# A change to a kernel

A Trainium2 kernel in raw Bass. Each change is traced through the code before it is run; then its result is given, and at the end why.

## The inputs

From the reference program:

~~~python
D_MODEL = 1024
BATCH = 1
SEQ = 128
DEPTH = 2
DEC_BATCH = 1
DEC_SEQ = 256
PAST_LEN = 128
GRID_W = 64
HEAD_DIM = 64
ROPE_BASE = 10000.0
QBLOCK = 128
A_HEADS = 8
A_KV_HEADS = 2
WINDOW = 128
B_HEADS = 8
B_DK = 64
B_DV = 64
RET_CHUNK = 128
C_HEADS = 16
NB_ROWS = 8
NB_COLS = 16
D_FF = 2816
N_EXPERTS = 8
TOP_K = 2
D_FF_EXPERT = 2816
N_EVEN = (DEPTH + 1) // 2
N_ODD = DEPTH // 2
EPS = 1e-6
NEG = -1e30
A_Q = A_HEADS * HEAD_DIM
A_KV = A_KV_HEADS * HEAD_DIM
B_QK = B_HEADS * B_DK
B_V = B_HEADS * B_DV
IN_EVEN = A_Q + 2 * A_KV + 2 * B_QK + 2 * B_V
MIX_EVEN = A_Q + B_V
C_W = C_HEADS * HEAD_DIM
kernel_name = 'hybrid_diffusion_prefix_step'
_drawn_inputs = setup_inputs
def setup_inputs(seed: int = 0) -> dict:
    key = jax.random.key(seed)
    ks = jax.random.split(key, 32)
    def nrm(i, shape, scale):
        return jax.random.normal(ks[i], shape, jnp.float32) * scale
    D = D_MODEL
    base = jnp.asarray(np.log(2.0 ** (5 + np.arange(B_HEADS)) - 1.0), jnp.float32)
    return {
        'x_prompt': nrm(0, (BATCH, SEQ, D), 1.0),
        'x_sample': nrm(1, (DEC_BATCH, DEC_SEQ, D), 1.0),
        'cache_a_k': nrm(2, (DEC_BATCH, N_EVEN, PAST_LEN, A_KV_HEADS, HEAD_DIM), 1.0),
        'cache_a_v': nrm(3, (DEC_BATCH, N_EVEN, PAST_LEN, A_KV_HEADS, HEAD_DIM), 1.0),
        'state_ret_fwd': nrm(4, (DEC_BATCH, N_EVEN, B_HEADS, B_DK, B_DV), 1.0),
        'state_ret_bwd': nrm(5, (DEC_BATCH, N_EVEN, B_HEADS, B_DK, B_DV), 1.0),
        'cache_c_k': nrm(6, (DEC_BATCH, N_ODD, PAST_LEN, C_HEADS, HEAD_DIM), 1.0),
        'cache_c_v': nrm(7, (DEC_BATCH, N_ODD, PAST_LEN, C_HEADS, HEAD_DIM), 1.0),
        'c': nrm(8, (DEC_BATCH, D), 1.0),
        'c_ctx': nrm(9, (D,), 1.0),
        'mod_w': nrm(10, (DEPTH, D, 6 * D), D ** -0.5),
        'mod_b': nrm(11, (DEPTH, 6 * D), 0.02),
        'norm1_g': 1.0 + nrm(12, (DEPTH, D), 0.02),
        'norm2_g': 1.0 + nrm(13, (DEPTH, D), 0.02),
        'final_g': 1.0 + nrm(14, (D,), 0.02),
        'ev_w_in': nrm(15, (N_EVEN, D, IN_EVEN), D ** -0.5),
        'ev_w_out': nrm(16, (N_EVEN, MIX_EVEN, D), MIX_EVEN ** -0.5),
        'ev_sink': nrm(17, (N_EVEN, A_HEADS), 0.5),
        'ev_ret_logit_fwd': base + nrm(18, (N_EVEN, B_HEADS), 0.1),
        'ev_ret_logit_bwd': base + nrm(19, (N_EVEN, B_HEADS), 0.1),
        'ev_ffn_w_gu': nrm(20, (N_EVEN, D, 2 * D_FF), D ** -0.5),
        'ev_ffn_w_down': nrm(21, (N_EVEN, D_FF, D), D_FF ** -0.5),
        'od_w_qkv': nrm(22, (N_ODD, D, 3 * C_W), D ** -0.5),
        'od_w_out': nrm(23, (N_ODD, C_W, D), C_W ** -0.5),
        'od_rpb': nrm(24, (N_ODD, C_HEADS, 2 * NB_ROWS - 1, 2 * NB_COLS - 1), 0.1),
        'od_w_router': nrm(25, (N_ODD, D, N_EXPERTS), D ** -0.5),
        'od_moe_w_gu': nrm(26, (N_ODD, N_EXPERTS, D, 2 * D_FF_EXPERT), D ** -0.5),
        'od_moe_w_down': nrm(27, (N_ODD, N_EXPERTS, D_FF_EXPERT, D), D_FF_EXPERT ** -0.5),
    }
def setup_inputs(seed=0):
    import zlib
    import numpy as np
    out = dict(_drawn_inputs(seed))
    spreads = {}
    factors = {'final_g': 7.888, 'ev_sink': 8.0, 'od_rpb': 3.055}
    for name, (base, spread) in spreads.items():
        noise = np.random.default_rng([zlib.crc32(name.encode()), seed]).standard_normal(out[name].shape)
        drawn = base * np.exp(spread * noise) if base else spread * noise
        out[name] = jnp.asarray(drawn.astype(out[name].dtype))
    for name, factor in factors.items():
        out[name] = (out[name] * factor).astype(out[name].dtype)
    return out
~~~

## The kernel

This version passes the check below. Parts that the changes do not touch are left out, as marked.

~~~python
from contextlib import ExitStack
import numpy as np
import concourse.bass as bass
from concourse import mybir
F32 = mybir.dt.float32
F32R = mybir.dt.float32r
I32 = mybir.dt.int32
U32 = mybir.dt.uint32
ALU = mybir.AluOpType
ACT = mybir.ActivationFunctionType
AX = mybir.AxisListType.X
P = 128
D = 1024
KD = D // P
T = 3
DH = 64
GRID_W = 64
# ... lines 18 to 20 left out
C_W = C_HEADS * DH
# ... lines 22 to 25 left out
FF = 2816
E = 8
# ... lines 28 to 32 left out
BLK = 1024
SB = 4
FS = 512
NS = -(-FF // FS)
FF_PH = []
for _s in range(NS):
    for _g in range(2):
        _n = min(FS, FF - _s * FS)
        _j = FF_PH[-1][2] + FF_PH[-1][3] if FF_PH else 0
        FF_PH.append((_s, _g, _j, KD * _n // BLK, _s * FS, _n))
GB = FF_PH[-1][2] + FF_PH[-1][3]
# ... lines 44 to 46 left out
OV = 32
CAP = P + OV
XT = 2
FAR = 1 << 20
# ... lines 51 to 66 left out
assert EB % RM == 0 and T * P - CAP <= XT * P
assert IN_EVEN % 512 == 256 and EB % RAW == 0 and EB % HL == 0 and (MOD_STEP * SB) % RAW == 0
PADW = 127
# ... lines 70 to 76 stand in the diff
    _at += _n
NCONST = _at
def constants():
    c = np.zeros((P, NCONST), np.float32)
    def put(name, a):
        o, n = CONSTS[name]
        c[:, o:o + n] = np.asarray(a, np.float64).reshape(P, n)
    i = np.arange(P)
    put("ident", np.eye(P))
    put("ones", np.ones((P, P)))
# ... lines 87 to 92 stand in the diff
        for r in rows:
            sel[:, r, m] = 1
    put("sel", sel.reshape(P, 4 * P))
    nf = DH // 4
    inv = 10000.0 ** (-np.arange(nf, dtype=np.float32) / np.float32(nf))
    t = np.arange(2 * P)
    ang = np.stack([(t // GRID_W)[:, None] * inv, (t % GRID_W)[:, None] * inv], 1).astype(np.float32)
    cos, sin = np.cos(ang), np.sin(ang)
    put("ropec", np.concatenate([cos, cos], -1).reshape(2, P, DH).transpose(1, 0, 2))
    put("ropes", np.concatenate([-sin, sin], -1).reshape(2, P, DH).transpose(1, 0, 2))
    m0 = np.zeros((P, 2, 3 * P))
    m0[:, 0, 2 * P:] = np.where(i[None, :] + P - i[:, None] <= P, 0, NEG)
# ... lines 105 to 111 left out
    put("decay_at", np.tile(np.concatenate([i + 1, P - i]), (P, 1)))
    put("kcol", np.stack([P - 1 - i, i], 1))
    cq = i % GRID_W
    ck = np.arange(GRID_W)
    start = np.clip(cq - NB_COLS // 2, 0, GRID_W - NB_COLS)
    ok = (ck[None] >= start[:, None]) & (ck[None] < start[:, None] + NB_COLS)
    put("cmask", np.where(ok, 0, NEG))
    return c
def build(nc, a, outs):
    (x_prompt, x_sample, cache_a_k, cache_a_v, st_f, st_b, cache_c_k, cache_c_v, c_in, c_ctx, mod_w, mod_b,
     norm1_g, norm2_g, final_g, w_in, w_out0, sink, lg_f, lg_b, w_gu, w_down, w_qkv, w_out1, rpb, w_router,
     moe_gu, moe_down, const) = a
# ... lines 124 to 129 stand in the diff
            return ctx.enter_context(nc.semaphore(name))
        top = [0]
        def sb(name, shape, dt=F32, at=None):
            n = 4 * int(np.prod(shape[1:]))
            n = (n + 31) // 32 * 32
            o = top[0] if at is None else at
            h = nc.alloc_sbuf_tensor_at(name, shape, dt, offset=o)
            if at is None:
                top[0] = o + n
            return h
# ... lines 140 to 158 left out
        orow = sb("orow", [P, 2, T], U32)
# ... lines 160 to 171 left out
        oF = sb("oF", [P, DB, OV])
        oT = sb("oT", [P, KD, OV])
        eg = sb("eg", [P, FS])
        og = sb("og", [P, P])
        y_hi_t = sb("y_hi_t", [P, D], F32R)
        y_lo_t = sb("y_lo_t", [P, D], F32R)
        yo = sb("yo", [P, 2 * P])
# ... lines 179 to 184 stand in the diff
        top[0] = act_at + 12 * 1024
        wr = sb("wr", [P, KD, E])
        wr_hi = sb("wr_hi", [P, KD, E], F32R)
        wr_lo = sb("wr_lo", [P, KD, E], F32R)
        logits = sb("logits", [P, T, E])
        best = sb("best", [P, T, 8])
        best_i = sb("best_i", [P, T, 8], U32)
# ... lines 192 to 224 left out
        more = sb("more", [P, NCONST - CONSTS["ropec"][0]])
# ... lines 226 to 259 left out
        cm = sb("cm", [P, GRID_W])
        assert max(ff_top, top0, top[0], moe_top) <= nc.sbuf_usable_end, (ff_top, top0, top[0], nc.sbuf_usable_end)
        ps = ctx.enter_context(nc.psum_tensor("ps", [P, 8, 512], F32))
        def cst(name):
            o, n = CONSTS[name]
            base = CONSTS["ropec"][0]
            return keep[:, o:o + n] if o < base else more[:, o - base:o - base + n]
        ident = cst("ident")
        cs_by_k = cs4[:, 0:4 * KD].rearrange("p (k c) -> p k c", c=4)
        w_loaded = [sem(f"w_loaded{i}") for i in range(RAW)]
        hi_done = sem("hi_done")
        lo_done = sem("lo_done")
# ... lines 272 to 278 stand in the diff
        mg_v = sem("mg_v")
# ... lines 280 to 295 left out
        h_rows = sem("h_rows")
# ... lines 297 to 318 left out
        at_zs = sem("at_zs")
# ... lines 320 to 326 stand in the diff
        kdup_v = sem("kdup_v")
# ... lines 328 to 340 left out
        mix_done = sem("mix_done")
# ... lines 342 to 348 stand in the diff
        c1_in = sem("c1_in")
# ... lines 350 to 359 left out
        e_gu = sem("e_gu")
# ... lines 361 to 366 stand in the diff
        yo_out = sem("yo_out")
# ... lines 368 to 371 left out
        x_ga = sem("x_ga")
# ... lines 373 to 396 left out
        oh_v = sem("oh_v")
# ... lines 398 to 400 left out
        oht_ps = sem("oht_ps")
        oht_ev = sem("oht_ev")
# ... lines 403 to 481 left out
        TURN[GB + 3] = NS - 1
        def turned_at(b, nt):
            return [(TURN[b], t) for t in range(min(nt, 2)) if b in TURN] + \
                   [(TURN[b - 1], 2) for _ in range(nt - 2) if b - 1 in TURN]
# ... lines 486 to 494 stand in the diff
        block = ctx.enter_context(nc.Block())
        @block.sync
        def _(sp):
            def load(b, src):
                sp.wait_ge(lo_done, b + 1)
                view = rawb[:, slot_r(b), :]
                if len(src.shape) == 3:
                    view = view.rearrange("p (k n) -> p k n", n=src.shape[2])
                sp.dma_start(view, src).then_inc(w_loaded[slot_r(b)], 16)
# ... lines 504 to 506 left out
            def load_chunks(ch, w):
                for bs, o, n in ch:
                    rows = BLK // n
# ... lines 510 to 513 left out
            def load_ff(b0, gu, down):
                guv = kn(gu)
                for s, g, j, k, o, n in FF_PH:
                    rows = BLK // n
# ... lines 518 to 522 left out
            with sp.Fori(0, MOD_CH // MOD_STEP) as it:
                for c in range(MOD_STEP):
                    for i in range(SB):
# ... lines 526 to 528 left out
                        sp.dma_start(rawb[:, j % RAW, :].rearrange("p (k n) -> p k n", n=512),
                                     mw[:, 2 * i:2 * i + 2, bass.ds(col, 512)]).then_inc(w_loaded[j % RAW], 16)
# ... lines 531 to 540 left out
            with sp.Fori(0, E) as e:
                gu = kn(moe_gu[0, bass.ds(e, 1)].rearrange("e d n -> (e d) n"))
                down = moe_down[0, bass.ds(e, 1)].rearrange("e d n -> (e d) n")
                for s, g, j0, nb, o, n in FF_PH:
                    rows = BLK // n
# ... lines 546 to 550 left out
                for j in range(DB):
                    sp.wait_ge(m_free, e * EB + (GB + j + 1))
                    sp.dma_start(moe_raw(GB + j), down[j * P:(j + 1) * P, :]).then_inc(m_ld[(GB + j) % RM], 16)
        @block.gpsimd
        def _(pool):
            pool.dma_start(crow[0:8, :], c_ctx.rearrange("(k p) -> k p", p=P)).then_inc(crow_in, 16)
            pool.dma_start(crow[8:16, :], c_in[0].rearrange("(k p) -> k p", p=P)).then_inc(crow_in, 16)
            nkeep = CONSTS["ropec"][0]
            pool.dma_start(keep[:, :], const[:, 0:nkeep]).then_inc(keep_in, 16)
# ... lines 560 to 562 left out
            o1 = CONSTS["ones"][0]
            pool.wait_ge(mr_z, 1)
# ... lines 565 to 571 stand in the diff
            for d, src in enumerate((lg_f, lg_b)):
                pool.dma_start(lg[:, 1 + d, :], src[0].partition_broadcast(P)).then_inc(lg_in, 16)
                for u in range(2):
                    pool.dma_start(lg[DH * u:DH * (u + 1), 0, 4 * d:4 * d + 4],
                                   src[0].rearrange("(i u) -> u i", u=2)[u].partition_broadcast(DH),
                                   allow_slow_non_contiguous=True).then_inc(lg_in, 16)
# ... lines 578 to 584 stand in the diff
            pool.dma_start(padded.rearrange("(h r) c -> h r c", r=DR)[:, :, 48:48 + 2 * NB_COLS - 1],
                           rpb[0][:, NB_ROWS - 4:NB_ROWS + 3, :]).then_inc(pad_in, 16)
            def norm_rows(n):
# ... lines 588 to 592 left out
                for q in range(3):
                    c0 = lay * 6 * D + (3 * half + q) * D
                    pool.dma_start(mrow[32 * q + 4:32 * q + 5, :], mod_b[lay:lay + 1, c0 - lay * 6 * D:c0 - lay * 6 * D + D])\
# ... lines 596 to 603 left out
            def norm_mods(n):
                for q in range(3):
                    c0 = (n // 2) * 6 * D + (3 * (n % 2) + q) * D
                    pool.dma_start(mrow[32 * q:32 * q + 4, :], mods[:, c0:c0 + D]).then_inc(m_in, 16)
# ... lines 608 to 630 left out
            pool.wait_ge(x_upd, 12)
# ... lines 632 to 642 stand in the diff
                for qt in range(2):
                    for rq in range(2):
                        for u in range(2):
                            row = (2 * i + u) * DR + 3 - (2 * qt + rq)
                            src = bass.AP(padded.tensor, row * PADW, [[1, GRID_W], [PADW, 4], [1, GRID_W]])
                            pool.dma_start(bmr[GRID_W * rq:GRID_W * (rq + 1), i % 2, 2 * qt + u, :, :], src)\
                                .then_inc(bm_in[i % 2], 16)
            bias_load(0)
            for i in range(8):
# ... lines 652 to 656 left out
                v = bm[:, i % 2, :, :, P:].rearrange("p a b (k c) -> p (a b) k c", c=GRID_W)
                m = cm[:, :].unsqueeze(1).unsqueeze(1).to_broadcast([P, 4, 4, GRID_W])
                nc.gpsimd.tensor_tensor(v, bmr[:, i % 2, :, :, ::-1], m, ALU.add).then_inc(bm_ok, 1)
# ... lines 660 to 662 left out
            pool.wait_ge(stored, 16 * 8)
# ... lines 664 to 673 stand in the diff
                                   yo[g * OV:(g + 1) * OV, :]).then_inc(yo_out, 16)
            pool.wait_ge(yo_out, 64 * E)
            pool.wait_ge(routed, 2)
            for c in range(2):
                for t in range(T):
                    pool.indirect_dma_start(oy[:, c, t, :], None, over,
                                            bass.IndirectOffsetOnAxis(ap=orow[:, c, t:t + 1], axis=0),
                                            bounds_check=E * OV - 1, oob_is_err=False).then_inc(oy_in, 16)
            for t in range(T):
                pool.wait_ge(h_rows, 13 + t)
# ... lines 684 to 687 left out
        def _(pe):
# ... lines 689 to 720 left out
            def norm(n, turn):
                norm_bc(n)
                turn_in(turn, lambda t, k: h[:, t, k * P:(k + 1) * P], lambda t: pe.wait_ge(h_rows, T * n + t + 1))
# ... lines 724 to 738 left out
            def dense(ch, base, gates=None, before_last=None):
                for c, (bs, o, n) in enumerate(ch):
# ... lines 741 to 744 left out
                    rows = BLK // n
                    for i, b in enumerate(bs):
                        pe.wait_ge(lo_done, b + 1 + RAW)
                        for kk in range(rows):
                            k = i * rows + kk
                            for t in range(T):
# ... lines 751 to 753 left out
                                mm = mm3(ps[:, idx % 6, 0:n], hT_hi[:, k, t * P:(t + 1) * P],
                                         hT_lo[:, k, t * P:(t + 1) * P], wblk(whi, b, n)[:, kk, :],
                                         wblk(wlo, b, n)[:, kk, :], k == 0, k == KD - 1)
# ... lines 757 to 759 left out
            def prep(lay, i):
                p0, proj = (4, proj1) if lay else (0, proj0)
# ... lines 762 to 768 stand in the diff
                        pe.wait_ge(at_kT, ki)
                    for c in range(4):
                        if lay == 0:
                            src = kdup[:, c, P * ki:P * (ki + 1)]
                        else:
                            src = (ck1[:, P * i:P * (i + 1)], proj[:, 1, C_W + P * i:C_W + P * (i + 1)],
                                   proj[:, 2, C_W + P * i:C_W + P * (i + 1)],
                                   proj[:, 0, C_W + P * i:C_W + P * (i + 1)])[c]
                        mm = nc.tensor.transpose(ps[:, kb, c * P:(c + 1) * P], src, ident)
# ... lines 778 to 909 left out
            def feed(nt, b0):
# ... lines 911 to 923 left out
                for s, g, j, nb, o, n in FF_PH:
                    rows = BLK // n
# ... lines 926 to 938 left out
                for j in range(DB):
                    begin(GB + j)
                    w_hi, w_lo = (wblk(w, b0 + GB + j, 512) for w in (whi, wlo))
                    for t in range(nt):
                        if j == 0:
                            pe.wait_ge(sg_a, T * NS)
                            if t:
                                pe.wait_ge(gu_v, T * (NS - 1) + 2 * t - 1)
                        if j % 4 == 0:
                            pe.wait_ge(ft_lo, T * (j // 4) + t + 1)
                        for half in range(2):
                            mm = mm3(ps[:, 2 * t + half, :], fT_hi[:, j, t * P:(t + 1) * P],
# ... lines 951 to 968 stand in the diff
                yc = slice(512 * half, 512 * (half + 1))
                nc.tensor.matmul(o, ohT[:, m * P:(m + 1) * P], y_hi_t[:, yc], start=True, stop=False)
                return nc.tensor.matmul(o, ohT[:, m * P:(m + 1) * P], y_lo_t[:, yc], start=False, stop=True)
            def scatter_last(e, i, within=True):
                if i == 0:
                    pe.wait_ge(y_lo, e + 1)
                if i == 4 and within:
                    pe.wait_ge(e_flo, e * NS + 1)
                if isinstance(e, int) or i > 1:
                    pe.wait_ge(sc_v, e * 6 + max(i - 1, 0))
# ... lines 979 to 985 stand in the diff
                pe.wait_ge(ga_lo, e * 2 + 2)
                def turn(s):
                    pe.wait_ge(e_gu, e * NS + (s + 1))
                    if s < 2:
                        pe.wait_ge(sc_v, e * 6 + 3 * (s + 1))
                    else:
                        pe.wait_ge(e_flo, e * NS + (s - 1))
                    for c in range(WIDTH[s] // P):
                        mm = nc.tensor.transpose(ps[:, 6 + s % 2, c * P:(c + 1) * P], eg[:, c * P:(c + 1) * P], ident)
                    if more:
                        if s:
                            pe.wait_ge(e_fhi, e * NS + s)
                        mm = nc.tensor.transpose(ps[:, 3, P:2 * P], og[:, :], ident)
                    mm.then_inc(e_ft, 1)
                def begin(b):
# ... lines 1001 to 1013 stand in the diff
                    pe.wait_ge(lo_done, e * EB + (B_MOE + b + 1 + RAW))
                for s, g, j0, nb, o, n in FF_PH:
                    rows = BLK // n
                    for i in range(nb):
                        b = j0 + i
                        begin(b)
                        for kk in range(rows):
                            k = i * rows + kk
                            if k == 0 and s:
                                pe.wait_ge(e_gu if g else e_sg, e * NS + s)
                            mm = mm3(ps[:, g, 0:n], eT_hi[:, k, :], eT_lo[:, k, :], moe_cols(whi, b, n)[:, kk, :],
                                     moe_cols(wlo, b, n)[:, kk, :], k == 0, k == KD - 1,
                                     None if more or kk else m_free)
                        mm.then_inc(pe_used, 1)
                    if more:
# ... lines 1029 to 1031 left out
                        if g and s:
                            pe.wait_ge(e_fhi, e * NS + s)
# ... lines 1034 to 1040 left out
                for j in range(DB):
                    b = GB + j
                    begin(b)
                    if j == 0:
                        pe.wait_ge(e_sg, e * NS + NS)
                    if j % 4 == 0:
                        pe.wait_ge(e_flo, e * NS + (j // 4 + 1))
                    w_hi, w_lo = (moe_cols(w, b, 512) for w in (whi, wlo))
                    for half in range(2):
                        mm = mm3(ps[:, 4 + half, :], eF_hi[:, j, :], eF_lo[:, j, :], w_hi[:, half, :], w_lo[:, half, :],
                                 j == 0, j == DB - 1, None if more or half else m_free)
                    mm.then_inc(pe_used, 1)
                    if more and (j % 4 == 3 or j == DB - 1):
                        for jj in range(j // 4 * 4, j + 1):
                            for q in range(4):
                                mm = nc.tensor.matmul(ps[q * OV:(q + 1) * OV, 2, 0:2 * P], oF[:, jj, :],
                                                      moe_raw(GB + jj)[:, q * 2 * P:(q + 1) * 2 * P], start=(jj == 0),
                                                      stop=(jj == DB - 1))
                        mm.then_inc(m_free, j % 4 + 1)
            def extra(e, p):
                def at(n, v):
                    return e * (XT * n) + p * n + v
# ... lines 1063 to 1069 stand in the diff
                pe.wait_ge(x_glo, at(2, 2))
                pe.wait_ge(x_otv, at(1, 1))
                for s, g, j0, nb, o, n in FF_PH:
                    rows = BLK // n
                    for i in range(nb):
                        b = j0 + i
                        pe.wait_ge(x_lo, at(EB, b + 1 + RAW))
                        for kk in range(rows):
                            k = i * rows + kk
# ... lines 1079 to 1082 left out
                    if g:
                        pe.wait_ge(x_gu, at(NS, s + 1))
# ... lines 1085 to 1087 left out
                        pe.wait_ge(x_flo, at(NS, s + 1))
# ... lines 1089 to 1103 left out
            nc.tensor.transpose(ps[:, 6, 0:16], crow[:, :], ident[0:16, 0:16]).then_inc(cc_t, 1)
            pe.wait_ge(cs_lo, 1)
            with pe.Fori(0, MOD_CH // MOD_STEP) as it:
                for c in range(MOD_STEP):
                    for i in range(SB):
# ... lines 1109 to 1112 left out
                        for kk in range(2):
# ... lines 1114 to 1116 left out
                            mm = nc.tensor.matmul(ps[:, c, :], cs4[:, 4 * k:4 * k + P], wblk(wlo, j, 512)[:, kk, :],
                                                  start=False, stop=(k == KD - 1))
# ... lines 1119 to 1123 left out
            dense(IN_CH, 0, 1)
# ... lines 1125 to 1131 stand in the diff
                    proj0[:, t, O_QR + P * (k - 4):O_QR + P * (k - 3)], lambda t: pe.wait_ge(mix_done, t + 1))
# ... lines 1133 to 1145 left out
            for t in range(T):
                for k in range(KD):
                    mm = mm3(ps[:, t, 0:E], hT_hi[:, k, t * P:(t + 1) * P], hT_lo[:, k, t * P:(t + 1) * P],
                             wr_hi[:, k, :], wr_lo[:, k, :], k == 0, k == KD - 1)
# ... lines 1150 to 1152 left out
            for t in range(T):
                for m in range(t + 1):
                    mm = nc.tensor.matmul(ps[:, 3 + t, 0:E], cst("before") if m == t else cst("ones"), msk[:, m, :],
                                          start=(m == 0), stop=(m == t))
            for m in range(T):
                mm = nc.tensor.matmul(ps[:, 6, 0:E], cst("ones"), msk[:, m, :], start=(m == 0), stop=(m == T - 1))
# ... lines 1159 to 1164 stand in the diff
                n_tok = pe.value_load(counts[0:1, bass.ds(e, 1)], min_val=0, max_val=T * P)
# ... lines 1166 to 1173 left out
            with pe.If(most < CAP + 1):
                pe.nop()
# ... lines 1176 to 1188 left out
        def _(act):
# ... lines 1190 to 1348 left out
            def expert(e):
# ... lines 1350 to 1358 left out
                for b in range(EB):
                    conv(e * EB + b + HL)
                    if b in TURN:
                        s, n = TURN[b], WIDTH[TURN[b]]
                        act.wait_ge(e_ft, e * NS + s + 1)
# ... lines 1364 to 1376 left out
                    if b == OH_TURN:
                        act.wait_ge(oht_ps, e + 1)
                        nc.scalar.activation(ohT[:, :], ps[:, 6, 0:T * P], ACT.Copy).then_inc(oht_ev, 1)
# ... lines 1380 to 1382 left out
            def extra(e, p):
# ... lines 1384 to 1399 left out
                for half in range(2):
                    act.wait_ge(x_ga, at(2, half + 1))
# ... lines 1402 to 1411 left out
                for s, g, j0, nb, o, n in FF_PH:
# ... lines 1413 to 1417 left out
                    else:
                        act.wait_ge(x_ft, at(NS, s + 1))
# ... lines 1420 to 1502 left out
        def _(dve):
# ... lines 1504 to 1511 left out
            def norm_rows(n):
                dve.wait_ge(nsq, T * (n + 1))
                nc.vector.tensor_scalar(st[:, 3:6], st[:, 0:3], 1.0 / D, EPS, ALU.mult, ALU.add).then_inc(nms, 1)
# ... lines 1515 to 1518 left out
                for t in range(T):
# ... lines 1520 to 1525 left out
                    if n == 4:
                        ins.then_inc(h_rows, 1)
                        continue
                    chain(ins)
                    nc.vector.tensor_tensor(h[:, t, :], h[:, t, :], ps[:, 4 * kind + 2:4 * kind + 4, :]
                                            .rearrange("p a n -> p (a n)"), ALU.add).then_inc(h_rows, 1)
# ... lines 1532 to 1556 left out
            def add_to_x(t, cols, src):
                chain(nc.vector.tensor_tensor(tmp_w[:, t, cols], src, gate[:, min(t, 1), cols], ALU.mult))
# ... lines 1559 to 1566 stand in the diff
                if c == 1:
                    dve.wait_ge(tb_a, 1)
                    chain(nc.vector.tensor_tensor(logd[:, :, :], logd[:, :, :], lgt[:, :, :], ALU.subtract))
                    for d in range(2):
                        ins = nc.vector.tensor_scalar(kdec[:, d, :], logd[:, 1 + d, :], cst("kcol")[:, d:d + 1], None,
# ... lines 1572 to 1577 left out
                if c == 4:
# ... lines 1579 to 1581 left out
                    for z, (d, t) in enumerate(((0, 0), (0, 1), (1, 0), (1, 2))):
                        nc.vector.tensor_tensor(kd[:, z, :].rearrange("p (n d) -> p n d", d=DH),
                                                proj0[:, t, O_KR:O_VR].rearrange("p (n d) -> p n d", d=DH),
# ... lines 1585 to 1591 stand in the diff
                    return cst(name).unsqueeze(1).to_broadcast([P, h1 - h0, P])
                chain(nc.vector.tensor_tensor(dm[:, h0:h1, :], dm[:, h0:h1, :], over_heads("is_ahead"), ALU.mult))
                chain(nc.vector.tensor_tensor(dm2[:, h0:h1, :], dm2[:, h0:h1, :], over_heads("is_behind"), ALU.mult))
                chain(nc.vector.tensor_tensor(dm[:, h0:h1, :], dm[:, h0:h1, :], dm2[:, h0:h1, :], ALU.add))
            def rotary(t):
# ... lines 1597 to 1599 left out
                cos = cst("ropec").rearrange("p (t d) -> p t d", t=2)[:, t - 1].unsqueeze(1).to_broadcast([P, nh, DH])
# ... lines 1601 to 1603 left out
                s4 = cst("ropes").rearrange("p (t a b) -> p t a b", t=2, a=4)[:, t - 1]
                for q in range(2):
                    sn = s4[:, q::2, :].unsqueeze(1).to_broadcast([P, nh, 2, DH // 4])
                    chain(nc.vector.tensor_tensor(r4[:, :, q::2, :], v4[:, :, 1 - q::2, :], sn, ALU.mult))
# ... lines 1608 to 1614 stand in the diff
                                          s3.unsqueeze(2).to_broadcast([P, 2, 2, DH])).then_inc(kdup_v, 1)
            def attention(lay):
                npair, u0, m0 = (4, 0, 0) if lay == 0 else (8, 24, 12)
                proj = proj0 if lay == 0 else proj1
                def scaled(n):
# ... lines 1620 to 1628 left out
                    else:
# ... lines 1630 to 1633 left out
                        nc.vector.scalar_tensor_tensor(out=s_sc[:, g % 2, :], in0=ps[:, g % 2, 0:w], scalar=SCALE,
                                                       in1=mask, op0=ALU.mult, op1=ALU.add).then_inc(at_sc, 1)
# ... lines 1636 to 1643 left out
                    if lay == 0 and u == 1:
                        dve.wait_ge(at_m, g + 1)
                        nc.vector.tensor_tensor(a_es[:, m % 3, :], a_neg[:, m % 3, :], sinks[:, 0, 2 * i:2 * i + 2],
                                                ALU.add).then_inc(at_zs, 1)
# ... lines 1648 to 1661 left out
                for n in range(N + 3):
# ... lines 1663 to 1667 left out
                        group_norm(n)
# ... lines 1669 to 1675 stand in the diff
                                              .to_broadcast([P, 8, DH]), ALU.mult))
                dve.wait_ge(u_ps, 4)
                for d, z in ((0, 1), (1, 3)):
                    nc.vector.tensor_tensor(SS[:, d, :, :], SS[:, d, :, :],
                                            ps[:, 4 + z, 0:4 * DH].rearrange("p (a b) -> p a b", b=DH), ALU.add).then_inc(ss_v, 1)
# ... lines 1681 to 1707 left out
            def group_norm(n):
# ... lines 1709 to 1712 left out
                elif n < 2 * T:
                    dve.wait_ge(gn_q, n - T + 1)
                    nc.vector.tensor_reduce(gst[:, 1, n - T, :], heads(gn2[:, n - T, :]), AX, ALU.add).then_inc(gn_q, 1)
# ... lines 1716 to 1749 left out
            def one_hot(e):
# ... lines 1751 to 1756 stand in the diff
                nc.vector.tensor_tensor(eT_lo[sl], ps[:, 6 + half, :].rearrange("p (k n) -> p k n", n=P),
                                        eT_hi[sl].bitcast(F32), ALU.subtract).then_inc(ga_lo, 1)
            def scattered(e, i):
# ... lines 1760 to 1762 left out
                nc.vector.scalar_tensor_tensor(out=acc[:, m, cols], in0=ps[:, 6 + half, :], scalar=comb[:, m, e:e + 1],
                                               in1=acc[:, m, cols], op0=ALU.mult, op1=ALU.add).then_inc(sc_v, 1)
# ... lines 1765 to 1768 left out
            def expert(e):
# ... lines 1770 to 1773 left out
                for b in range(EB):
                    conv(e * EB + b + HL)
                    if b in TURN:
                        s, n = TURN[b], WIDTH[TURN[b]]
                        dve.wait_ge(e_fhi, e * NS + s + 1)
                        nc.vector.tensor_tensor(eF_lo[:, 4 * s:4 * s + n // P, :],
                                                ps[:, 6 + s % 2, 0:n].rearrange("p (c m) -> p c m", m=P),
                                                eF_hi[:, 4 * s:4 * s + n // P, :].bitcast(F32), ALU.subtract).then_inc(e_flo, 1)
                    if b in U_END:
                        s, n = U_END[b], WIDTH[U_END[b]]
                        dve.wait_ge(pe_used, B_MOE + e * EB + b + HL)
                        dve.wait_ge(e_sg, e * NS + s + 1)
# ... lines 1786 to 1789 left out
                        split_y(e)
# ... lines 1791 to 1798 stand in the diff
            def extra(e, p):
# ... lines 1800 to 1802 left out
                for m in range(T):
                    ins = nc.vector.tensor_scalar(oh[:, m, 0:P], cst("slots")[:, 0:P], xpos[:, m:m + 1], None, ALU.is_equal)
                ins.then_inc(x_oh, 1)
                dve.wait_ge(x_oh, at(1, 1))
                nc.vector.tensor_scalar(xpos[:, :], xpos[:, :], -1.0 * P, None, ALU.add).then_inc(x_xp, 1)
# ... lines 1808 to 1816 left out
                for s, g, j0, nb, o, n in FF_PH:
                    for b in range(j0, j0 + nb):
                        conv(b)
                    if g:
                        dve.wait_ge(x_pe, at(EB, j0 + nb + HL))
                        dve.wait_ge(x_sg, at(NS, s + 1))
                        nc.vector.tensor_tensor(eg[:, 0:n], eg[:, 0:n], ps[:, 1, 0:n], ALU.mult).then_inc(x_gu, 1)
                        dve.wait_ge(x_fhi, at(NS, s + 1))
# ... lines 1825 to 1832 left out
                for i in range(6):
# ... lines 1834 to 1836 left out
                    nc.vector.scalar_tensor_tensor(out=acc[:, m, cols], in0=ps[:, 6 + half, :],
                                                   scalar=comb[:, m, bass.ds(e + 1, 1)], in1=acc[:, m, cols],
                                                   op0=ALU.mult, op1=ALU.add).then_inc(x_scv, 1)
            def route():
# ... lines 1841 to 1850 left out
                    chain(nc.vector.tensor_scalar(m1[:, t, :], cst("experts"), best_f[:, t, 0:1], None, ALU.is_equal))
                    chain(nc.vector.tensor_scalar(m2[:, t, :], cst("experts"), best_f[:, t, 1:2], None, ALU.is_equal))
                nc.vector.tensor_tensor(msk[:, :, :], m1[:, :, :], m2[:, :, :], ALU.add).then_inc(rt_v, 1)
# ... lines 1854 to 1875 left out
            def over_rows():
# ... lines 1877 to 1889 left out
                nc.vector.tensor_scalar(orow[:, :, :], orf[:, :, :], 1.0 * FAR, None, ALU.add).then_inc(routed, 1)
# ... lines 1891 to 1941 left out
            norm(3, 5)
# ... lines 1943 to 1948 stand in the diff
                ahead_moe[0] += 1
# ... lines 1950 to 1958 left out
            with dve.If(most < CAP + 1):
                dve.nop()
            with dve.Else():
                with dve.Fori(0, E) as e:
# ... lines 1963 to 1968 left out
                    with dve.Else():
                        nc.vector.tensor_scalar(xpos[:, :], posm[:, :, bass.ds(e, 1)].rearrange("p t o -> p (t o)"), -1.0 * CAP,
                                                None, ALU.add).then_inc(x_xp, 1)
# ... lines 1972 to 1977 left out
            for t in range(T):
# ... lines 1979 to 1982 left out
                nc.vector.tensor_tensor(x[:, t, :], x[:, t, :], acc[:, t, :], ALU.add).then_inc(x_upd, 1)
# ... lines 1984 to 2000 left out
        args.append(nc.dram_tensor(name, a.shape, mybir.dt.from_np(a.dtype), kind="ExternalInput").ap())
# ... lines 2002 to 2005 left out
~~~

## The check

Each version is built for the chip and then run in the instruction-level simulator with its race detector on. The run must end, and the outputs must be finite and agree with the reference within bounds. A version can fail by a data race, a semaphore race, a deadlock, NaN or inf, wrong values, a read of memory that it has not written, or a refusal by the build. The simulator fills memory that was never written with NaN and refuses most reads of bytes that still belong to an earlier tile.

## Change 1, to the kernel above

~~~diff
--- before.py
+++ after.py
@@ -70,7 +70,7 @@
 DR = 7
 CONSTS = {}
 _at = 0
-for _name, _n in (("ident", P), ("ones", P), ("before", P), ("slots", CAP), ("experts", E), ("orow", E), ("sel", 4 * P),
+for _name, _n in (("ident", P), ("ones", P), ("before", P), ("slots", CAP), ("experts", E), ("orow", E), ("tok", T), ("sel", 4 * P),
                   ("ropec", 2 * DH), ("ropes", 2 * DH), ("mask0", 2 * 3 * P), ("ahead", P), ("behind", P),
                   ("is_ahead", P), ("is_behind", P), ("decay_at", 2 * P), ("kcol", 2), ("cmask", GRID_W)):
     CONSTS[_name] = (_at, _n)
@@ -87,6 +87,7 @@
     put("before", i[:, None] < i[None, :])
     put("slots", np.tile(np.arange(CAP), (P, 1)))
     put("experts", np.tile(np.arange(E), (P, 1)))
+    put("tok", (np.arange(T)[None, :] * P + i[:, None]) - FAR)
     put("orow", np.tile(np.arange(E) * OV - P - FAR, (P, 1)))
     sel = np.zeros((4, 32, 4, P))
     for m, rows in enumerate(((0, 2, 4), (1, 3, 4), (0, 2, 4, 5), (1, 3, 4, 5))):
@@ -124,6 +125,7 @@
     y_prompt, y_sample, new_a_k, new_a_v, new_f, new_b, new_c_k, new_c_v = outs
     mods = nc.dram_tensor("mods_scratch", [4, 2 * MOD_CH * 512], F32).ap()
     over = nc.dram_tensor("over_scratch", [E * OV, D], F32).ap()
+    rows = nc.dram_tensor("rows_scratch", [T * P, D], F32).ap()
     padded = nc.dram_tensor("rpb_scratch", [C_HEADS * DR, PADW], F32).ap()
     with ExitStack() as ctx:
         def sem(name):
@@ -179,6 +181,9 @@
         oh = sb("oh", [P, T, CAP])
         ohT = sb("ohT", [P, T * P], F32R)
         xpos = sb("xpos", [P, T])
+        gidx = sb("gidx", [P, 2], U32)
+        hg = sb("hg", [P, D])
+        hgo = sb("hgo", [P, D])
         oy = sb("oy", [P, 2, T, D], at=top[0])
         rawx = sb("rawx", [P, RM - RAW, BLK])
         moe_top = top[0] + 4 * BLK
@@ -272,7 +277,6 @@
         pe_used = sem("pe_used")
         x_in = sem("x_in")
         keep_in = sem("keep_in")
-        more_in = sem("more_in")
         crow_in = sem("crow_in")
         g_in = sem("g_in")
         m_in = sem("m_in")
@@ -320,7 +324,6 @@
         at_done = sem("at_done")
         kv_in = sem("kv_in")
         lg_in = sem("lg_in")
-        s0_in = sem("s0_in")
         tb_a = sem("tb_a")
         tb_v = sem("tb_v")
         kd_v = sem("kd_v")
@@ -342,7 +345,6 @@
         pad_z = sem("pad_z")
         pad_in = sem("pad_in")
         pad_out = sem("pad_out")
-        cm_in = sem("cm_in")
         bm_z = sem("bm_z")
         bm_in = [sem("bm_in0"), sem("bm_in1")]
         bm_ok = sem("bm_ok")
@@ -361,6 +363,12 @@
         e_ft = sem("e_ft")
         e_fhi = sem("e_fhi")
         e_flo = sem("e_flo")
+        row_out = sem("row_out")
+        hg_z = sem("hg_z")
+        gi_ps = sem("gi_ps")
+        gi_v = sem("gi_v")
+        hg_in = sem("hg_in")
+        hgo_in = sem("hgo_in")
         go_ps = sem("go_ps")
         go_ev = sem("go_ev")
         yo_ev = sem("yo_ev")
@@ -486,9 +494,10 @@
         WIDTH = {ph[0]: ph[5] for ph in FF_PH}
         Y_LAST = 1
         SCATTER = {b: i for i, b in enumerate((4, 6, 8, 13, 15, 17))}
-        OH_TURN = GB + 5
-        ONE_HOT = GB + 10
-        GATHER = {GB + 12: 0, GB + 14: 1}
+        OH_TURN = GB + 1
+        ONE_HOT = GB + 2
+        INDEX = GB + 5
+        GATHER = {GB + 13: 0, GB + 15: 1}
         GROUPS = {n: min(4, n // P) for n in WIDTH.values()}
         GN_ROOT = 12
         GM_DONE = [0, T * len(IN_CH)]
@@ -565,7 +574,7 @@
             for q in range(3):
                 pool.dma_start(mrow[32 * q + 5:32 * q + 6, :].rearrange("p (a b) -> p a b", b=P),
                                const[0:8, o1:o1 + P].unsqueeze(0)).then_inc(ones_in, 16)
-            pool.dma_start(more[:, :], const[:, nkeep:NCONST]).then_inc(more_in, 16)
+            pool.dma_start(more[:, :], const[:, nkeep:NCONST]).then_inc(kv_in, 16)
             pool.dma_start(ck0[:, :], cache_a_k[0, 0].rearrange("t h d -> t (h d)")).then_inc(kv_in, 16)
             pool.dma_start(cv0[:, :], cache_a_v[0, 0].rearrange("t h d -> t (h d)")).then_inc(kv_in, 16)
             pool.dma_start(sinks[:, 0, :], sink[0].partition_broadcast(P)).then_inc(kv_in, 16)
@@ -578,7 +587,7 @@
             for d, src in enumerate((st_f, st_b)):
                 for u in range(2):
                     pool.dma_start(S0[DH * u:DH * (u + 1), d, :, :],
-                                   src[0, 0].rearrange("(i u) k v -> u k i v", u=2)[u]).then_inc(s0_in, 16)
+                                   src[0, 0].rearrange("(i u) k v -> u k i v", u=2)[u]).then_inc(lg_in, 16)
             pool.wait_ge(pad_z, 1)
             pool.dma_start(padded, padrow[:, :]).then_inc(pad_out, 16)
             pool.wait_ge(pad_out, 16)
@@ -632,11 +641,11 @@
             pool.dma_start(ck1[:, :], cache_c_k[0, 0].rearrange("t h d -> t (h d)")).then_inc(c1_in, 16)
             pool.dma_start(cv1[:, :], cache_c_v[0, 0].rearrange("t h d -> t (h d)")).then_inc(c1_in, 16)
             oc = CONSTS["cmask"][0]
-            pool.dma_start(cm[:, :], const[:, oc:oc + GRID_W]).then_inc(cm_in, 16)
+            pool.dma_start(cm[:, :], const[:, oc:oc + GRID_W]).then_inc(c1_in, 16)
             for r in range(2):
                 nc.gpsimd.memset(bm[:, r, :, :, 0:P], 0.0).then_inc(bm_z, 1)
             pool.wait_ge(pad_in, 16)
-            pool.wait_ge(cm_in, 16)
+            pool.wait_ge(c1_in, 48)
             def bias_load(i):
                 if i >= 2:
                     pool.wait_ge(bm_ok, i - 1)
@@ -664,10 +673,25 @@
             pool.wait_ge(x_upd, 18)
             pool.dma_start(wr[:, :, :], kn(w_router[0]), allow_slow_non_contiguous=True).then_inc(wr_in, 16)
             pool.wait_ge(gate_ps, 4)
+            nc.gpsimd.memset(hg[:, :], 0.0)
+            nc.gpsimd.memset(hgo[:, :], 0.0).then_inc(hg_z, 1)
+            for t in range(T):
+                pool.wait_ge(h_rows, 10 + t)
+                pool.dma_start(rows[t * P:(t + 1) * P, :], h[:, t, :]).then_inc(row_out, 16)
             nc.gpsimd.memset(acc[:, :, :], 0.0).then_inc(acc_z, 1)
-            pool.wait_ge(h_rows, 12)
             pool.dma_start(gbc[:, :], final_g.partition_broadcast(P)).then_inc(g_in, 16)
+            def gather_rows(e):
+                pool.wait_ge(gi_v, e + 1)
+                pool.indirect_dma_start(hg[:, :], None, rows, bass.IndirectOffsetOnAxis(ap=gidx[:, 0:1], axis=0),
+                                        bounds_check=T * P - 1, oob_is_err=False).then_inc(hg_in, 16)
+                pool.indirect_dma_start(hgo[0:OV, :], None, rows, bass.IndirectOffsetOnAxis(ap=gidx[0:OV, 1:2], axis=0),
+                                        bounds_check=T * P - 1, oob_is_err=False).then_inc(hgo_in, 16)
+            pool.wait_ge(hg_z, 1)
+            pool.wait_ge(row_out, 48)
+            gather_rows(0)
             for e in range(E):
+                if e < E - 1:
+                    gather_rows(e + 1)
                 pool.wait_ge(yo_ev, e + 2)
                 for g in range(4):
                     pool.dma_start(over[e * OV:(e + 1) * OV, g * 2 * P:(g + 1) * 2 * P],
@@ -762,7 +786,7 @@
                 kb, qb = (6, 7) if lay and i == 0 else (4, 5)
                 if lay and i == 0:
                     pe.wait_ge(gm_ev, GM_DONE[1] + 3 * T)
-                    pe.wait_ge(c1_in, 32)
+                    pe.wait_ge(c1_in, 48)
                 if lay == 1 or i % 2 == 0:
                     ki = i // 2 if lay == 0 else 2 + i
                     if ki:
@@ -951,18 +975,28 @@
                                      fT_lo[:, j, t * P:(t + 1) * P], w_hi[:, half, :], w_lo[:, half, :],
                                      j == 0, j == DB - 1)
                     mm.then_inc(pe_used, 1)
+            def index():
+                for w, c in ((P, 0), (OV, 1)):
+                    for m in range(T):
+                        mm = nc.tensor.matmul(ps[0:w, 6, c:c + 1], oh[:, m, P * c:P * c + w], cst("tok")[:, m:m + 1],
+                                              start=(m == 0), stop=(m == T - 1))
+                return mm
             def gather(half):
+                for c in range(4):
+                    k = 4 * half + c
+                    mm = nc.tensor.transpose(ps[:, 6 + half, c * P:(c + 1) * P], hg[:, k * P:(k + 1) * P], ident)
+                return mm
+            def gather_over():
+                for k in range(KD):
+                    mm = nc.tensor.transpose(ps[:, 3, 2 * P + k * OV:2 * P + (k + 1) * OV], hgo[0:OV, k * P:(k + 1) * P],
+                                             ident[0:OV, 0:OV])
+                return mm
+            def gather_all(half):
                 for c in range(4):
                     k = 4 * half + c
                     for m in range(T):
                         mm = nc.tensor.matmul(ps[:, 6 + half, c * P:(c + 1) * P], h[:, m, k * P:(k + 1) * P],
                                               oh[:, m, 0:P], start=(m == 0), stop=(m == T - 1))
-                return mm
-            def gather_over():
-                for k in range(KD):
-                    for m in range(T):
-                        mm = nc.tensor.matmul(ps[:, 3, 2 * P + k * OV:2 * P + (k + 1) * OV], h[:, m, k * P:(k + 1) * P],
-                                              oh[:, m, P:CAP], start=(m == 0), stop=(m == T - 1))
                 return mm
             def scatter(m, half):
                 o = ps[:, 6 + half, :]
@@ -979,7 +1013,8 @@
                 scatter(i // 2, i % 2).then_inc(sc_ps, 1)
             def expert(e, more):
                 if more:
-                    pe.wait_ge(oh_v, e + 1)
+                    pe.wait_ge(hgo_in, e * 16 + 16)
+                    pe.nop()
                     gather_over().then_inc(go_ps, 1)
                 else:
                     pe.sem_inc(go_ps, 1)
@@ -1001,13 +1036,20 @@
                     if b in SCATTER:
                         scatter_last(e, SCATTER[b])
                     if b == OH_TURN:
-                        pe.wait_ge(e_flo, e * NS + NS)
+                        pe.wait_ge(e_flo, e * NS + NS - 1)
                         for m in range(T):
                             mm = nc.tensor.transpose(ps[:, 6, m * P:(m + 1) * P], oh[:, m, 0:P], ident)
                         mm.then_inc(oht_ps, 1)
-                    if b in GATHER:
+                    if b == INDEX:
                         pe.wait_ge(oht_ev, e + 1)
                         pe.wait_ge(oh_v, e + 2)
+                        index().then_inc(gi_ps, 1)
+                    if b in GATHER:
+                        if not GATHER[b]:
+                            pe.wait_ge(gi_v, e + 2)
+                            pe.wait_ge(hg_in, e * 16 + 32)
+                        else:
+                            pe.wait_ge(e_flo, e * NS + NS)
                         gather(GATHER[b]).then_inc(ga_ps, 1)
                     if b in TURN:
                         turn(TURN[b])
@@ -1063,7 +1105,7 @@
                 pe.wait_ge(x_scv, at(6, 1))
                 pe.wait_ge(x_oh, at(1, 1))
                 for half in range(2):
-                    gather(half).then_inc(x_ga, 1)
+                    gather_all(half).then_inc(x_ga, 1)
                 for m in range(T):
                     mm = nc.tensor.transpose(ps[:, 0, m * P:(m + 1) * P], oh[:, m, 0:P], ident)
                 mm.then_inc(x_ot, 1)
@@ -1125,7 +1167,7 @@
             retention()
             pe.wait_ge(rope_done, 2)
             pe.wait_ge(kdup_v, 4)
-            pe.wait_ge(kv_in, 48)
+            pe.wait_ge(kv_in, 64)
             attention(0)
             pe.wait_ge(at_done, 12)
             turn_in(1, lambda t, k: proj0[:, t, P * k:P * (k + 1)] if k < 4 else
@@ -1159,6 +1201,9 @@
             mm.then_inc(pos_ps, 1)
             pe.wait_ge(routed, 1)
             pe.wait_ge(oh_v, 1)
+            index().then_inc(gi_ps, 1)
+            pe.wait_ge(gi_v, 1)
+            pe.wait_ge(hg_in, 16)
             for half in range(2):
                 gather(half).then_inc(ga_ps, 1)
             with nc.Fori(0, E, engines=(mybir.EngineType.PE,), hint_back_edge=True) as e:
@@ -1559,8 +1604,8 @@
                 nc.vector.tensor_tensor(x[:, t, cols], x[:, t, cols], tmp_w[:, t, cols], ALU.add).then_inc(x_upd, 1)
             def tables(c):
                 if c == 0:
-                    dve.wait_ge(lg_in, 96)
-                    dve.wait_ge(more_in, 16)
+                    dve.wait_ge(lg_in, 160)
+                    dve.wait_ge(kv_in, 64)
                     nc.vector.scalar_tensor_tensor(out=lgt[:, :, :], in0=lg[:, :, :], scalar=-1.0, in1=lg[:, :, :],
                                                    op0=ALU.mult, op1=ALU.max).then_inc(tb_v, 1)
                     chain(nc.vector.tensor_scalar(logd[:, :, :], lg[:, :, :], 0.0, None, ALU.min))
@@ -1585,7 +1630,7 @@
                                                 kdec[:, d, :].unsqueeze(2).to_broadcast([P, 8, DH]), ALU.mult)\
                             .then_inc(kd_v, 1)
                 if c == 5:
-                    dve.wait_ge(kv_in, 48)
+                    dve.wait_ge(kv_in, 64)
                     chain(nc.vector.tensor_scalar(sinks[:, 1, :], sinks[:, 0, :], -1.0, None, ALU.mult))
             def both_decays(h0, h1):
                 def over_heads(name):
@@ -1608,7 +1653,7 @@
                 nc.vector.tensor_tensor(proj0[:, t, 0:nh * DH], rot[:, 0, :], rot[:, 1, :], ALU.add).then_inc(rope_done, 1)
                 dve.wait_ge(rope_done, t)
             def double_keys():
-                dve.wait_ge(kv_in, 48)
+                dve.wait_ge(kv_in, 64)
                 for c, src in enumerate((ck0[:, :], proj0[:, 1, O_KA:O_VA], proj0[:, 2, O_KA:O_VA], proj0[:, 0, O_KA:O_VA])):
                     s3 = src.rearrange("p (g d) -> p g d", g=2)
                     nc.vector.tensor_copy(kdup[:, c, :].rearrange("p (g u d) -> p g u d", g=2, u=2),
@@ -1669,7 +1714,7 @@
                     if n == 2:
                         ahead.to((B_OUT0, B_OUT1)[lay] + HL)
             def retention():
-                dve.wait_ge(s0_in, 64)
+                dve.wait_ge(lg_in, 160)
                 chain(nc.vector.tensor_tensor(SS[:, :, :, :].rearrange("p a b d -> p (a b) d"),
                                               S0[:, :, :, :].rearrange("p a b d -> p (a b) d"),
                                               cdec[:, :, :].rearrange("p a b -> p (a b)").unsqueeze(2)
@@ -1751,6 +1796,10 @@
                 for m in range(T):
                     ins = nc.vector.tensor_scalar(oh[:, m, :], cst("slots"), posm[:, m, e:e + 1], None, ALU.is_equal)
                 ins.then_inc(oh_v, 1)
+            def row_index(e):
+                dve.wait_ge(gi_ps, e + 1)
+                nc.vector.tensor_scalar(gidx[0:OV, 1:2], ps[0:OV, 6, 1:2], 1.0 * FAR, None, ALU.add)
+                nc.vector.tensor_scalar(gidx[:, 0:1], ps[:, 6, 0:1], 1.0 * FAR, None, ALU.add).then_inc(gi_v, 1)
             def gathered(half, n):
                 dve.wait_ge(ga_hi, n)
                 sl = (slice(None), slice(4 * half, 4 * half + 4), slice(None))
@@ -1791,8 +1840,10 @@
                     if b in SCATTER:
                         scattered(e, SCATTER[b])
                     if b == ONE_HOT:
-                        dve.wait_ge(oht_ev, e + 1)
+                        dve.wait_ge(oht_ps, e + 1)
                         one_hot(e + 1)
+                    if b == INDEX:
+                        row_index(e + 1)
                     if b in GATHER:
                         gathered(GATHER[b], e * 2 + 3 + GATHER[b])
                 conv((e + 1) * EB + HL)
@@ -1943,6 +1994,7 @@
             nc.vector.memset(posm[:, :, E:], 0.0)
             route()
             one_hot(0)
+            row_index(0)
             ahead_moe = [0]
             while ahead_moe[0] < HL:
                 moe_lo(dve, ahead_moe[0])
~~~

### Trace

1. Hunks in order.
- `CONSTS` gains `("tok", T)` before `sel`, and `constants()` fills it with `t*128+i-FAR`.
- A DRAM tensor `rows` [384, 1024] is added.
- SBUF gains `gidx` [P,2] U32, and `hg` and `hgo` [P,D].
- Semaphores `more_in`, `s0_in` and `cm_in` go. `row_out`, `hg_z`, `gi_ps`, `gi_v`, `hg_in` and `hgo_in` come.
- `OH_TURN` becomes GB+1, `ONE_HOT` GB+2, `INDEX` GB+5, and `GATHER` {GB+13:0, GB+15:1}.
- Pool: `more` counts on `kv_in`, S0 on `lg_in`, `cm` on `c1_in`. `hg` and `hgo` are zeroed, `h` is stored to `rows`, and `gather_rows` is called.
- PE: `index()` writes bank 6. `gather` and `gather_over` become transposes of `hg` and `hgo` (banks 6/7 and 3), while `gather_all` serves the extra passes. New waits appear.
- DVE: wait counts change and `row_index` is added.

2. Merged counts. `lg_in` has 2 × (1 + 2) = 6 DMAs plus 4 for S0, which is 10 × 16 = 160, and both waits say 160. `kv_in` has `more`, `ck0`, `cv0` and `sinks`, which is 64, and the printed waits say 64. `c1_in` has `ck1`, `cv1` and `cm`, which is 48, on Pool and PE. Each wait demands the full sum, so no partial mix of increments can meet it. These close.

3. Constants. `tok` sits before `ropec`, so `cst("tok")` resolves into `keep`, which `const[:, 0:nkeep]` loads. Its values lie between -1048576 and -1048193, all exact in fp32. A filled slot gives index t*128+i. An empty slot gives 0 + FAR = 1048576, above `bounds_check=T * P - 1` = 383, so that row is skipped with `oob_is_err=False`. The old data or the memset zero stays there, which is finite. `ohT` holds no token for such a slot, so the scatter ignores it.

4. Bank 6 under the earlier turns. FF=2816 and FS=512 give NS=6. `turn(s)` uses bank 6+s%2, so s=4 is the last user of bank 6 and s=5 uses bank 7 at b=GB+3. `OH_TURN` at GB+1 waits `e_flo, e*NS+NS-1`, meaning s=4 has been read. `index()` at GB+5 waits `oht_ev, e+1`, so ACT has read bank 6. `gather(0)` at GB+13 waits `gi_v, e+2`, so DVE has read the index columns. `gather(1)` at GB+15 waits `e_flo, e*NS+NS`, so s=5 has left bank 7. Bank use closes.

5. Does the second `start=True` in `index()` destroy column 0? The Trainium skill's PSUM page says `first_mm` clears bits, not data, over the bank and the quadrants written. The c=0 group is complete by then, so its data stays. No fault here.

6. `oh` reuse. `one_hot(e+1)` now waits `oht_ps, e+1`, which the last transpose of `oh` increments. The earlier reader, `index()` for this e, ran one expert before and was seen through `gi_ps`. The PE wait `oh_v, e+2` stands before the next `index()`. Closed.

7. `hg` reuse. `gather_rows(e+1)` waits `gi_v >= e+2`. That follows `gi_ps` of the index issued at GB+5 of expert e, after the transposes of `hg` in expert e-1. Matmuls start and complete in program order by the TensorE page, so those reads are finished. `rows` is stored first, and Pool waits `row_out, 48` before the first gather. The memsets are ordered through `hg_z, 1`, incremented by the second of two memsets over all partitions. Each core handles its own partitions in order.

8. `hgo` reuse. With `more`, PE waits `hgo_in, e*16+16` before reading. In the other branch there is only `pe.sem_inc(go_ps, 1)`, so nothing printed waits for that `hgo` DMA before `gather_rows(e+1)` issues another into the same tile. The DMA page says two DMAs on one queue are not ordered. In that branch, if it is taken at count <= P, every overflow index is FAR and no row is written. Real bytes therefore do not collide, though a detector that counts the whole destination could object. The selection of `more` is in lines left out. This remains a possible fault.

9. Counts of `hg_in` on Pool. `gather_rows(0)` before the loop gives 16. In `for e in range(E)` with E=8, the guard `if e < E - 1:` calls `gather_rows(e + 1)` at e=0..6:
- e=0 gives 32.
- e=3 gives 80.
- e=6 gives 128.
- e=7 makes no call.

The total is 8 × 16 = 128. Pool's printed code after the loop has no other increment of `hg_in`.

10. Counts of `hg_in` on PE. Before the loop, `pe.wait_ge(hg_in, 16)` is met. Inside `nc.Fori(0, E, ...)`, at b=GB+13, stands `pe.wait_ge(hg_in, e * 16 + 32)`:
- e=0 asks for 32, supplied by `gather_rows(1)`.
- e=3 asks for 80, supplied.
- e=6 asks for 128, supplied by `gather_rows(7)`.
- e=7 asks for 7*16+32 = 144, while the semaphore ends at 128.

11. Could expert 7 skip this wait? `if b in GATHER:` tests only b, and `if not GATHER[b]:` holds for half 0. GB+13 is inside the body, since the down phase has DB=22 blocks. The Fori runs e = 0..7 with e a register value, so no build-time test drops the last trip.

The rest of the kernel expects a ninth gather too. DVE calls `one_hot(e + 1)` and `row_index(e + 1)` with e=7, which the memset `posm[:, :, E:]` provides for. `gathered(GATHER[b], e * 2 + 3 + GATHER[b])` then waits for that gather's results. The old gather read `h` and `oh` on chip, needed no DMA, and so could run a harmless ninth time. The new one depends on a ninth DMA that is never issued.

12. Consequence at e=7. PE reaches GB+13, and `gi_v >= 9` is met by `row_index(8)`. The `hg_in >= 144` wait then never ends. The last down-projection blocks are not computed, so DVE stalls on `ga_hi` or `pe_used` and the last `y` is never split. Pool, needing `yo_ev >= 9`, would not help even if released, because no further `gather_rows` follows.

No DMA uses the ninth index values, so they do no harm here.

13. The extra passes use `gather_all` with `h` and `oh` as before, and `x_ga` is unchanged. `hg` and `hgo` add 8 KiB per partition. The limits depend on layout lines left out, so the total cannot be formed.

14. Ranking. The stall at e=7 on `hg_in` (128 supplied, 144 asked) is certain on every schedule. The unordered `hgo` DMAs of step 8 would come earlier, but they write no common bytes if the branch is chosen as assumed, and they depend on unseen lines. The forecast is a hang of PE in the last expert.

Verdict before the run: it deadlocks (chance of passing: 4 in 100).

### Result

The version failed with a data race.

~~~text
RaceCondition: Single-core race (core 0)
WRITE(gidx_84) without proper synchronization with prior op READ(gidx_84) that updates hgo_in to 48, but this WRITE only waited on hgo_in >= 32.
Prior Instruction I-1426 :  PL DMACopy out=[dt.float32@hgo_86_set:[[1024, 32], [1, 1024]]] in=[dt.float32@rows_scratch_set:[[1024, 384], [1, 1024]], dt.uint32@gidx_84_set+1:[[2, 32], [1, 1]], R[Pool_val_383_1424]] queue=qPoolDynamic mode=Copy oob_is_err=False cce_op=AluOpType.bypass single_packet=False ant_dge_precooked=False  update:S[hgo_in]+=16
Current Instruction I-15373 : DVE TensorScalarPtr wait:S[gi_ps]>=4 out=[dt.uint32@gidx_84_set+1:[[2, 32], [1, 1]]] in=[dt.float32@ps_set+3073:[[4096, 32], [1, 1]], 1048576] op0=AluOpType.add reverse0=False op1=AluOpType.bypass reverse1=False apply_transpose=False is_tensor_scalar_addr=False is_scalar_tensor_tensor=False is_tensor_tensor_scan=False negate_second_output=False 
~~~

## Trying a fix

The earlier operation, I-1426, is the third `hgo` gather, `gather_rows(2)`; it reads `gidx[0:OV, 1:2]` and brings `hgo_in` to 48. The current one, I-15373, is the DVE write in `row_index(3)`, which waits `gi_ps` >= 4. PE gives that count at `INDEX` of expert 2, but waits `hgo_in, e * 16 + 16` only under `if more:`. Without `more` only 32, from expert 1, is covered. Step 8 saw the missing wait, not the reuse of `gidx`. The change's placement of the wait is the fault; waiting in both branches orders `gidx` and `hgo`. Steps 9 to 11 also hold: at e=7 `hg_in` is asked for 144 against 128. The guard goes, and the padding becomes -1. Pool then drains `hgo_in`.

~~~diff
--- before.py
+++ after.py
@@ -691,6 +691,5 @@
             gather_rows(0)
             for e in range(E):
-                if e < E - 1:
-                    gather_rows(e + 1)
+                gather_rows(e + 1)
                 pool.wait_ge(yo_ev, e + 2)
                 for g in range(4):
@@ -698,4 +697,5 @@
                                    yo[g * OV:(g + 1) * OV, :]).then_inc(yo_out, 16)
             pool.wait_ge(yo_out, 64 * E)
+            pool.wait_ge(hgo_in, 16 * (E + 1))
             pool.wait_ge(routed, 2)
             for c in range(2):
@@ -1013,6 +1013,6 @@
                 scatter(i // 2, i % 2).then_inc(sc_ps, 1)
             def expert(e, more):
+                pe.wait_ge(hgo_in, e * 16 + 16)
                 if more:
-                    pe.wait_ge(hgo_in, e * 16 + 16)
                     pe.nop()
                     gather_over().then_inc(go_ps, 1)
@@ -1992,5 +1992,5 @@
             dense(OUT_CH[1], n=2)
             norm(3, 5)
-            nc.vector.memset(posm[:, :, E:], 0.0)
+            nc.vector.memset(posm[:, :, E:], -1.0)
             route()
             one_hot(0)
~~~

PE now sees `hgo_in` at e*16+16 before `gi_ps` for the next index, so DVE overwrites `gidx` only after that gather. The ninth gather brings `hg_in` and `hgo_in` to 144 and meets the last PE wait. Its indices are FAR, so no row moves. No space is added. The risks are a left-out reader of the `posm` padding, and another fault in later experts or the extra passes that this race hid. Chance of passing: 77 in 100.

The patched version passed the check.

The pass confirms that the order now suffices. It was not run on a chip. The hang at e=7 was never shown by a run, and its mend was not tested alone. The `-1.0` padding and the final drain on `hgo_in` are therefore not proven needed. The wait stands earlier than the index reuse requires: without `more`, PE gives up its overlap with the `hgo` gather from the expert's start, while a wait just before `index()` at `INDEX` would do.

## Why change 1 failed

The deciding rule comes from the message, and the Trainium skill's DMA page agrees: a wait on its completion semaphore orders a DMA before another engine's later access to the same bytes, and nothing else here ordered this one. By the message, its reads of the offsets count as well as its writes. Column 0 of `gidx` has such a wait on every branch, at GB+13 of the expert before; column 1 had none without `more`. Before the change the gather was a matmul on `h` and `oh`, with no offset tile to reuse.

On a chip the overlap is unordered as well. If the skipped branch means no overflow rows, expert 2 never uses the `hgo` it disturbs and the next gather rewrites it. Harm is therefore unclear (not run).

The trace in hindsight. Step 8 went wrong. It saw that "nothing printed waits for that `hgo` DMA", but followed only the destination bytes. It never asked who overwrites the source of the offsets, `gidx[0:OV, 1:2]`. Step 7 traced reuse of `hg`, and no step traced reuse of `gidx`. Printed code showed it: `row_index` waited on `gi_ps` alone.

Step 8 also weakened the finding by reasoning about which rows would be written, whereas the message reports an access to `gidx` that no such reasoning covers. Step 14 ranked the missing `hgo_in` wait below the hang and forecast a hang, although the race was reported before the hang could be reached.

Steps 9 to 11 hold by the printed counts, but that hang was not reached. The patched version lacks it, since the unconditional `gather_rows(e + 1)` supplies the ninth increment. It also lacks the `hgo` overlap of step 8, because PE's wait now precedes the index that releases the next gather.

To carry over. When an on-chip read becomes an indirect DMA, trace reuse of the offset tile as well as the destination. Check that the completion wait protecting each exists on every branch, including the one that skips the consumer.
